# A change to a kernel

A Trainium2 kernel in raw Bass. Each change is traced through the code before it is run; then its result is given, and at the end why.

## The inputs

From the reference program:

~~~python
D_MODEL = 1024
BATCH = 1
SEQ = 256
DEPTH = 2
N_MIXERS = 2
N_MLA_LAYERS = (DEPTH + 1) // 2
N_SB_LAYERS = DEPTH // 2
BLOCK_Q = 128
EPS = 1e-6
MLA_HEADS = 8
MLA_Q_LORA = 384
MLA_KV_LORA = 256
MLA_NOPE = 128
MLA_ROPE = 64
MLA_V = 128
ROPE_THETA = 10000.0
POS_OFFSET_MAX = 4096
SB_HEADS = 8
SB_HEAD_DIM = D_MODEL // SB_HEADS
MEM_LEN = 256
MEM_HEADS = 4
MEM_HEAD_DIM = 128
D_FF = 4 * D_MODEL
NEG_BIG = -1e30
N_A_LAYERS = DEPTH // 2
N_B_LAYERS = DEPTH - N_A_LAYERS
ALPHA = (2.0 * DEPTH) ** 0.25
BETA = (8.0 * DEPTH) ** -0.25
LN_EPS = 1e-5
NEG_INF = -1e30
RET_HEADS = 4
RET_QK_DIM = D_MODEL // RET_HEADS
RET_V_DIM = 2 * D_MODEL // RET_HEADS
RET_CHUNK = 128
RET_IN = 2 * RET_HEADS * RET_QK_DIM + 2 * RET_HEADS * RET_V_DIM
NSA_HEADS = 16
NSA_GROUPS = 4
NSA_REP = NSA_HEADS // NSA_GROUPS
NSA_HEAD_DIM = D_MODEL // NSA_HEADS
N_BRANCH = 3
CMP_STRIDE = 16
CMP_LEN = 2 * CMP_STRIDE
CMP_HIDDEN = 256
SLC_BLOCK = 64
SLC_TOPK = 16
WINDOW = 512
Q_BLOCK = 128
def setup_inputs(seed=0):
    out = dict(first_inputs(seed))
    for name, value in second_inputs(seed + 1).items():
        if name != "x":
            out[name + "_2"] = value
    return out
def setup_inputs(seed=0):
    import zlib
    import numpy as np
    out = dict(_drawn_inputs(seed))
    spreads = {}
    factors = {'norm_mix': 3.725,
     'norm_cross': 8.0,
     'norm_mem': 7.554,
     'mla_g_q': 8.0,
     'mla_g_kv': 5.909,
     'ada_b_2': 3.32,
     'kv_ada_b_2': 29.213,
     'cmp_pe_2': 8.0,
     'cmp_b1_2': 62.566}
    for name, (base, spread) in spreads.items():
        noise = np.random.default_rng([zlib.crc32(name.encode()), seed]).standard_normal(out[name].shape)
        drawn = base * np.exp(spread * noise) if base else spread * noise
        out[name] = jnp.asarray(drawn.astype(out[name].dtype))
    for name, factor in factors.items():
        out[name] = (out[name] * factor).astype(out[name].dtype)
    return out
~~~

## The kernel

This version passes the check below. Parts that the changes do not touch are left out, as marked.

~~~python
import concourse.bass as bass
import numpy as np
from concourse import mybir
from contextlib import ExitStack
F32 = mybir.dt.float32
F32R = mybir.dt.float32r
I32 = mybir.dt.int32
U32 = mybir.dt.uint32
ALU = mybir.AluOpType
ACT = mybir.ActivationFunctionType
AX_X = mybir.AxisListType.X
P = 128
D = 1024
C = D // P
T = 256
TB = T // P
# ... lines 17 to 20 left out
MLA_H, Q_LORA, KV_LORA, NOPE, ROPE = 8, 384, 256, 128, 64
QC, KVC = Q_LORA // P, KV_LORA // P
SB_H, XA_H, HD = 8, 4, 128
# ... lines 24 to 28 left out
HC = PEER_H * 2
# ... lines 30 to 40 left out
HOT = 4
# ... lines 42 to 44 left out
BANKS = 4
# ... lines 46 to 49 left out
    for name, count in (("setup", 0), ("mla", 24), ("cross0", 6), ("mlp0", 16), ("sb", 8),
                        ("cross1", 6), ("mlp1", 16), ("retention", 16), ("groups", 12), ("route0", 18),
                        ("weigh0", T // 4), ("shared", 11), ("nsa", 9), ("route1", 18), ("weigh1", T // 4)):
# ... lines 53 to 55 left out
UNITS = first_units()
MODS = DEPTH * 48 + 16
def first_rows():
    start, n = {}, 0
    for name, count in (("mla", 4), ("cross0", 2), ("mlp0", FF), ("sb_values", C), ("sb", C), ("cross1", 2), ("mlp1", FF),
                        ("values", 2 * C), ("retention", 2 * C), ("experts0", P), ("compression", 4), ("nsa", 4), ("experts1", P)):
# ... lines 62 to 111 left out
    def up(self, k=1):
        self.n += k
        return self.n
def build(nc, I, out):
    with ExitStack() as ctx:
        def sb(name, shape, dt=F32):
            return ctx.enter_context(nc.sbuf_tensor(name, shape, dt))
        def sem(name):
            return ctx.enter_context(nc.semaphore(name))
        hT = sb("hT", [P, C, T])
        with ExitStack() as first_life:
            ring = first_life.enter_context(nc.sbuf_tensor("ring", [P, RING, PANEL], F32))
            xn = first_life.enter_context(nc.sbuf_tensor("xn", [P, C, T], F32))
# ... lines 125 to 128 left out
        x_high = sb("x_high", [P, C, T], F32R)
        x_low = sb("x_low", [P, C, T], F32R)
# ... lines 131 to 135 left out
        vecs = sb("vecs", [P, 3 * P])
        peT = sb("peT", [P, 2, CMP_LEN])
        mods = sb("mods", [P, MODS + 3 * C])
        shifts = mods[:, MODS:]
        cmp_w2 = sb("cmp_w2", [P, 2, 2, NSA_D])
        cmp_w2k = sb("cmp_w2k", [P, 2, 2, NSA_D])
        route = sb("route", [P, TB, 3, P])
# ... lines 143 to 147 left out
        std, rstd = spread[:, 0:2 * T], spread[:, 2 * T:4 * T]
# ... lines 149 to 161 left out
        V_MIX, V_CROSS, V_MEM, V_MLP, V_FINAL = 0, 16, 32, 48, 64
        V_GQ, V_GKV = 72, 75
        V_LNG, V_LNB, V_KVB, V_C = P, P + 32, P + 64, P + 80
        V_ADAB = 2 * P
        M_KV = 96
# ... lines 167 to 214 left out
        whole_x = sq[:, 0:C, :]
# ... lines 216 to 240 left out
        pqT = mem(HC, T)
        keysT = mem(HC, N_KEYS)
        score = [mem(HC, N_KEYS) for _ in range(TB)]
# ... lines 244 to 266 left out
        dve_step = sem("dve_step")
        act_step = sem("act_step")
        stats_done = sem("stats_done")
        mean_done = sem("mean_done")
        std_ready = sem("std_ready")
        centered = sem("centered")
# ... lines 273 to 278 stand in the diff
        ret_loaded = sem("ret_loaded")
        c_ready = sem("c_ready")
        trig_asked = sem("trig_asked")
        trig_ready = sem("trig_ready")
# ... lines 283 to 303 left out
        x_split = sem("x_split")
# ... lines 305 to 343 left out
        BANK_ORDER = (3, 0, 1, 2)
        def turned(b):
# ... lines 346 to 357 left out
        def _(sp):
# ... lines 359 to 362 left out
            def panels(count, issue, free):
                n0 = issued.n
                issued.up(count)
                looped = count >= 2 * RING and count % RING == 0
# ... lines 367 to 392 left out
            split, tile_freed = Count(), [None] * RING
# ... lines 394 to 429 left out
            sp.dma_start(hT[:, :, :], I["x"]).then_inc(x_loaded, 16)
            sp.dma_start(keep[:, :], I["keep_const"]).then_inc(const_loaded, 16)
            sp.dma_start(vecs[:, :], I["vectors"]).then_inc(vecs_loaded, 16)
# ... lines 433 to 483 left out
            def peer(l):
                column_tiles(I["peer_w_q_2"][l], 8)
                sp.wait_ge(unit_done, units.n - 7)
                sp.dma_start(keysT, I["peer_keys_2"][l]).then_inc(keys_loaded, 16)
                units.up(8)
                row_tiles(I["peer_u_2"][l], P)
                row_tiles(I["peer_v_2"][l], P)
                bare.up(P)
                units.up(2 + T // 4)
                panels_next()
# ... lines 494 to 547 left out
            for half in range(2):
                sp.wait_ge(out_ready, half + 1)
                sp.dma_start(out[:, 4 * half:4 * half + 4, :], hT[:, 4 * half:4 * half + 4, :]).then_inc(stored, 16)
            sp.wait_ge(stored, 32)
        @block.gpsimd
        def _(pool):
# ... lines 554 to 566 left out
        def _(pe):
            units, operands, loads = Count(), Count(), [0] * RING
            panels = Count()
            items, outs, hidden = Count(), Count(), Count()
            split, lifts, halved, earlies, cuts = Count(), Count(), Count(), Count(), Count()
# ... lines 572 to 585 left out
            def wait_operand():
                pe.wait_ge(operand_ready, operands.up())
# ... lines 588 to 637 left out
            def out_rows(count, src, dmas=1):
# ... lines 639 to 647 left out
                if count >= 2 * RING:
                    s0 = panels.n
# ... lines 650 to 656 left out
                    panels.up(count)
# ... lines 658 to 660 left out
            def column_products(dst, a, high, low, chunk_ready=None):
                pe.wait_ge(*high)
                for c in range(C):
                    if chunk_ready:
                        pe.wait_ge(*chunk_ready(c))
                    cols = w_high[:, a, c * P:(c + 1) * P]
                    nc.tensor.matmul(dst, cols, x_high[:, c, :], start=c == 0, stop=False)
                    nc.tensor.matmul(dst, cols, x_low[:, c, :], start=False, stop=False)
                pe.wait_ge(*low)
# ... lines 670 to 676 stand in the diff
                        q, a = k // 2, k % 2
# ... lines 678 to 691 stand in the diff
                units.up(count)
            def late_squares(to=7):
                for b in range(C // 2):
                    pe.wait_ge(h_squared, earlies.n * (C // 2) + b + 1)
# ... lines 696 to 698 left out
            def value_rows(first_bank, chunk_ready=None, beside=None):
                for k in range(C):
                    pe.wait_ge(high_ready, split.n + k + 1)
                    if chunk_ready:
                        pe.wait_ge(*chunk_ready(k))
                    for i, (x, w) in enumerate(((x_high, w_high), (x_low, w_high), (x_high, w_low))):
                        if i == 2:
                            pe.wait_ge(low_ready, split.n + k + 1)
# ... lines 707 to 712 left out
                    if beside:
                        beside(k)
                split.up(C)
            def split_token_rows(count):
                n0, m0, r0 = split.n, halved.n, cuts.n
                def tiles(j, opening=False):
                    for k in range(RING):
                        for half in range(2):
# ... lines 721 to 724 left out
                            for i, (x, w) in enumerate(((x_high, w_high), (x_low, w_high), (x_high, w_low))):
# ... lines 726 to 753 left out
            def attend(n, group, scores, turn, weigh, freed=(exp_done, 0)):
# ... lines 755 to 760 left out
                for i in range(n + 2):
                    if i + 1 < n:
                        begin(i + 1)
                    if 1 <= i <= n:
                        b = items.n + i - 1
                        pe.wait_ge(probs_ready, b + 1)
                        turn(i - 1, prob[:, b % 3, :], turned(b)).then_inc(probs_turned, 1)
# ... lines 768 to 892 left out
            def mla_weigh(p, *pT):
                for e in range(2):
                    cols = slice((2 * p + e) * HD, (2 * p + e + 1) * HD)
# ... lines 896 to 968 left out
            for g in range(2):
                for p in range(2):
# ... lines 971 to 973 left out
                    for e in range(2):
                        k = 2 * p + e
                        cols = slice((4 * g + k) * HD, (4 * g + k + 1) * HD)
                        nc.tensor.matmul(ps[:, 6 + p, e * T:(e + 1) * T], VT[:, 0, cols],
                                         sb_keep[:, 2 * g + p, e * T:(e + 1) * T], start=True, stop=True, skip_group_check=True)
                        mm = nc.tensor.matmul(ps[:, 6 + p, e * T + P:(e + 1) * T], VT[:, 1, cols],
# ... lines 980 to 987 left out
            def layer_norm(order=BANK_ORDER):
                for b in order:
                    wait_operand()
                    for c in (2 * b, 2 * b + 1):
                        mm = nc.tensor.matmul(ps[:, 7, 0:T], ones, hT[:, c, :], start=c == 2 * order[0],
                                              stop=c == 2 * order[-1] + 1)
                mm.then_inc(mean_done, 1)
                for b in range(C // 2):
                    pe.wait_ge(squared, norms.n * C // 2 + b + 1)
                    for c in (2 * b, 2 * b + 1):
                        mm = nc.tensor.matmul(ps[:, 7, 0:T], ones, sq[:, c, :], start=c == 0, stop=c == C - 1)
# ... lines 999 to 1006 stand in the diff
                    for i in range(4):
                        u = open_unit()
                        for k in range(4):
                            n = 4 * i + k
                            mm = nc.tensor.matmul(bank(u)[:, k * P:(k + 1) * P], pqT[:, n, b * P:(b + 1) * P],
# ... lines 1012 to 1014 left out
                t0, n0 = l * P, split.n
                u0 = UNITS[f"weigh{l}"]
# ... lines 1017 to 1037 left out
                for b in range(TB):
                    u = open_unit()
                    for k in range(3):
                        mm = nc.tensor.transpose(bank(u)[:, k * P:(k + 1) * P], route[:, b, k, :], ident)
# ... lines 1042 to 1091 left out
            pe.wait_ge(modulated, norms.n * C)
# ... lines 1093 to 1207 left out
        def _(act):
            stats, items, steps, relus = Count(), Count(), Count(), Count()
            split, pairs, row_highs, opens, halved = Count(), Count(), Count(), Count(), Count()
# ... lines 1211 to 1216 left out
            def exponentials(n, spans):
                a0, width = items.n, spans[-1][1]
                for i in range(n + 2):
                    if i >= 2:
                        a = a0 + i - 2
                        act.wait_ge(probs_turned, a + 1)
                        A(probT[:, a % 2, 0:width], turned(a)[:, 0:width], ACT.Copy).then_inc(turned_taken, 1)
                    if i < n:
                        a = a0 + i
                        act.wait_ge(exp_asked, a + 1)
                        for b, (lo, hi) in enumerate(spans):
                            ins = A(prob[:, a % 3, lo:hi], ps[:, 4 + a % 2, lo:hi], ACT.Exp,
                                    bias=small[:, 4 * (a % 2) + b:4 * (a % 2) + b + 1],
# ... lines 1230 to 1232 left out
            def pair_exponentials(n):
                a0 = items.n
                for i in range(n + 3):
# ... lines 1236 to 1239 left out
                    if i < n:
                        act.wait_ge(exp_asked, a0 + i + 1)
                        at = 4 * (i % 2)
                        for b, (lo, hi) in enumerate(CAUSAL_SPANS):
                            ins = A(prob_all[:, i % 4, lo:hi], pair_scores(i)[:, lo:hi], ACT.Exp,
                                    bias=small[:, at + b:at + b + 1], accum_out=small[:, at + 2 + b:at + 3 + b])
                        ins.then_inc(exp_done, 1)
                items.up(n)
            def cross_and_mlp(l, u0, rows0):
# ... lines 1249 to 1252 left out
                def opened(high):
                    act.wait_ge(panel_used, ROWS[f"cross{l}"] + 2)
                    high(0, 0, False)
                    for c in range(C):
                        act.wait_ge(h_ready, 2 * l * (C // 2) + c // 2 + 1)
                        A(x_high[:, c, :], hT[:, c, :], ACT.Copy,
                          scale=vecs[:, V_MLP + 8 * l + c:V_MLP + 8 * l + c + 1]).then_inc(x_rounded, 1)
                    high(1, 0, False)
                    for b in range(C // 2):
                        pair = slice(2 * b, 2 * b + 2)
                        A(sq[:, pair, :], hT[:, pair, :], ACT.Square).then_inc(h_squared, 1)
# ... lines 1264 to 1270 left out
            def high_columns(count, u0, tail=None, opened=None, first=None):
                n0, p0 = split.n, pairs.n
                def high(k, j, begun=True):
                    act.wait_ge(tile_loaded[k % RING], j * 32 + 16 * (n0 // RING + k // RING + 1))
                    if begun or k >= 2:
                        if k % 2 == 0:
                            act.wait_ge(tile_used, j * BANKS + (p0 + k // 2))
                        else:
                            act.wait_ge(unit_done, j * BANKS + (u0 + k // 2))
                    A(w_high[:, k % 2, :], tile_ring[:, k % RING, :], ACT.Copy).then_inc(high_ready, 1)
                def body(j, begun=True, ahead=True):
                    for q in range(BANKS):
                        for k in (2 * q + 2, 2 * q + 3):
                            if k < 2 * BANKS or ahead:
                                high(k, j, begun)
                        if first and not begun and q == 0:
                            first()
                        if tail:
                            tail(q, j, begun)
                if opened:
                    opened(high)
                else:
                    high(0, 0, False)
                    high(1, 0, False)
                n_it = count // BANKS
                body(0, False)
                if n_it > 2:
                    with act.Fori(1, n_it - 1) as j:
                        body(j)
                body(n_it - 1, ahead=False)
                split.up(2 * count)
                pairs.up(count)
            def token_rows(src, count, rows0, cleared):
                n0, r0, m0 = split.n, row_highs.n, halved.n
                def chunk(k, j):
                    A(x_high[:, k % RING, :], src[:, j * RING + k, :], ACT.Copy).then_inc(row_high, 1)
# ... lines 1307 to 1352 left out
            def behind_values(count, panel):
                def opened(high):
                    for k in range(2):
                        act.wait_ge(panel_used, panel + count - 1 + k)
                        high(k, 0, False)
                split.up(count)
                return opened
            def square_pairs(event):
                for b in range(C // 2):
                    act.wait_ge(h_ready, event * (C // 2) + b + 1)
                    pair = slice(2 * b, 2 * b + 2)
                    A(sq[:, pair, :], hT[:, pair, :], ACT.Square).then_inc(h_squared, 1)
# ... lines 1365 to 1367 left out
            for c in range(C):
                act.wait_ge(h_ready, C // 2 + c // 2 + 1)
                A(x_high[:, c, :], hT[:, c, :], ACT.Copy,
                  scale=vecs[:, V_MIX + 8 + c:V_MIX + 9 + c]).then_inc(x_rounded, 1)
# ... lines 1372 to 1379 left out
            high_columns(8, UNITS["sb"], opened=behind_values(C, panel))
            s0 = steps.up(8) - 8
            for i, b in enumerate(SB_ORDER):
# ... lines 1383 to 1388 left out
                A(sb_fail[:, b, :], sb_fail[:, b, :], ACT.Exp, scale=-1.0).then_inc(act_step, 1)
            for i, b in enumerate(SB_ORDER):
                act.wait_ge(act_step, s0 + i + i // 3 + 2)
                A(sb_fail[:, b, :], sb_fail[:, b, :], ACT.Ln, bias=1.0).then_inc(sb_logged, 1)
# ... lines 1393 to 1397 left out
            cross_and_mlp(1, UNITS["mlp1"], ROWS["mlp1"])
# ... lines 1399 to 1403 left out
            for c in range(C):
                act.wait_ge(final_normed, c + 1)
                for dst in (whole_x, x_high):
                    ins = A(dst[:, c, :], hT[:, c, :], ACT.Identity, bias=mods[:, c:c + 1], scale=mods[:, 8 + c:9 + c])
                ins.then_inc(final_shaped, 1)
                if c >= 3:
                    value_high(c - 1, panel)
            for k in range(C - 1, 2 * C):
                value_high(k, panel)
            norms = Count()
            def layer_norm(m=None, high=False):
                n = norms.up() - 1
                for b in range(C // 2):
                    act.wait_ge(centered, n * C // 2 + b + 1)
                    pair = slice(2 * b, 2 * b + 2)
                    A(sq[:, pair, :], hT[:, pair, :], ACT.Square).then_inc(squared, 1)
                deviation([D], eps_ln)
                if m is None:
# ... lines 1422 to 1431 stand in the diff
                t0, n0, u0 = l * P, split.n, UNITS[f"weigh{l}"]
                m0 = l * (2 + P - WEIGH_FROM) + 2
                def high(k, j, begun=True):
                    act.wait_ge(tile_loaded[k % RING], j * 16 + 16 * (n0 // RING + k // RING + 1))
                    if begun or k >= 2:
                        act.wait_ge(act_sums, j * RING + (t0 + k - 1))
                    A(w_high[:, k % 2, :], tile_ring[:, k % RING, :], ACT.Copy).then_inc(high_ready, 1)
# ... lines 1439 to 1445 left out
                def tiles(j):
                    for k in range(RING):
                        high(k + 2, j)
                        gelu(k, j)
                def rows_of(j, g):
                    own = range(HOT - ACT_ROWS[g % 2], HOT)
                    for k in own:
                        ins = A(hot_row[g % 2][:, k, :], iota, ACT.Abs,
                                bias=minus[:, 0, bass.ds(j * (2 * HOT * RING) + (HOT * g + k), 1)])
                    ins.then_inc(row_diff, 1)
                    act.wait_ge(row_diff, j * (2 * RING) + (l * T // HOT + g + 1))
                    for k in own:
                        tok_k = bass.ds(j * (2 * HOT * RING) + (HOT * g + k), 1)
                        ins = A(hot_row[g % 2][:, k, :], hot_row[g % 2][:, k, :], ACT.Relu, bias=slots[:, 2, tok_k],
                                scale=minus[:, 1, tok_k])
                    ins.then_inc(act_row_hot, 1)
                def weigh_tiles(j, ahead=True):
                    for k in range(RING):
                        high(WEIGH_FROM + k + 2, j)
# ... lines 1465 to 1469 left out
                act.wait_ge(unit_done, UNITS[f"route{l}"] + 8)
                for k in range(2):
                    high(k, 0, begun=False)
# ... lines 1473 to 1476 left out
                A(route[:, :, 2, :], route[:, :, 2, :], ACT.Exp).then_inc(pick_exp, 1)
# ... lines 1478 to 1486 left out
                for k in range(RING):
                    if k + 2 < RING:
                        high(P - RING + k + 2, 0)
                    gelu_apart(P - RING + k, 0)
                split.up(P)
                token_rows(gates, P, ROWS[f"experts{l}"], (gate_merged, m0 + P - WEIGH_FROM))
            high_columns(16, UNITS["retention"], opened=behind_values(2 * C, panel))
            act.wait_ge(unit_taken, UNITS["groups"])
            A(gT, gT, ACT.Silu).then_inc(silu_ready, 1)
            for h in range(RET_H):
                deviation([RET_DV], eps_ln)
            token_rows(oT, 2 * C, ROWS["retention"], (heads_ready, 1))
            layer_norm(24, high=True)
            peer(0)
            layer_norm(M_KV)
            for c in range(2):
                act.wait_ge(panel_used, ROWS["compression"] + 2 * (c + 1))
                A(hid_rows[:, c, :], ps[0:NSA_G * N_CMP, 4 + c, 0:CMP_HID], ACT.Gelu_apprx_tanh).then_inc(cmp_ready, 1)
            act.wait_ge(unit_taken, UNITS["nsa"] + 5)
            A(gate, gate, ACT.Sigmoid).then_inc(silu_ready, 1)
            act.wait_ge(pick_scored, 1)
            A(pick[:, :, :, 0:N_CMP], pick[:, :, :, 0:N_CMP], ACT.Exp).then_inc(pick_raised, 1)
            pair_exponentials(2 * NSA_H)
            opens.up()
            layer_norm(48 + 24, high=True)
            peer(1)
            layer_norm()
        @block.vector
        def _(v):
            units, steps, means, items, outs = (Count() for _ in range(5))
            operands, silus, picks = (Count() for _ in range(3))
            stds, bare, residuals = Count(), Count(), Count()
            split, row_highs, lifts, halved = Count(), Count(), Count(), Count()
            V = nc.vector
            def settle(k=1):
                v.wait_ge(dve_step, steps.up(k))
# ... lines 1523 to 1534 left out
            def copy_pair(dst):
                return lambda i, u: V.tensor_copy(dst[:, bass.ds(i * 2, 2), :], bank2(u))
            def copy_tokens(dst):
                return lambda i, u: V.tensor_copy(dst[:, :, bass.ds(i * 256, 256)], bank2(u))
            def low_columns(count, op, done=unit_done, taken=unit_taken, looped=True, beside=None, opened=None, first=None):
                n0, u0 = split.n, units.n
                def low(k, j):
                    v.wait_ge(high_ready, j * (2 * BANKS) + (n0 + k + 1))
                    V.tensor_tensor(w_low[:, k % 2, :], tile_ring[:, k % RING, :], w_high[:, k % 2, :].bitcast(F32),
                                    ALU.subtract).then_inc(low_ready, 1)
                def body(j, ahead=True, first=None):
                    for q in range(BANKS):
                        for k in (2 * q + 2, 2 * q + 3):
                            if k < 2 * BANKS or ahead:
                                low(k, j)
                        if first and q == 0:
                            first()
                        v.wait_ge(done, j * BANKS + (u0 + q + 1))
                        op(j * BANKS + q, u0 + q if looped else u0 + j * BANKS + q).then_inc(taken, 1)
                        if beside:
                            beside(q, j)
                if opened:
                    opened(low)
                else:
                    low(0, 0)
                    low(1, 0)
                n_it = count // BANKS
                if looped:
                    if first:
                        body(0, first=first)
                    with v.Fori(1 if first else 0, n_it - 1) as j:
                        body(j)
                else:
                    for j in range(n_it - 1):
                        body(j)
                body(n_it - 1, ahead=False)
                split.up(2 * count)
                units.up(count)
            def token_rows(src, count, beside=None):
                n0, r0, m0 = split.n, row_highs.n, halved.n
                def chunk(k, j):
                    v.wait_ge(row_high, j * RING + (r0 + k + 1))
                    V.tensor_tensor(x_low[:, k % RING, :], src[:, j * RING + k, :], x_high[:, k % RING, :].bitcast(F32),
                                    ALU.subtract).then_inc(x_cut, 1)
                def low(k, cols):
                    return V.tensor_tensor(w_low[:, k % 2, cols], tile_ring[:, k, cols], w_high[:, k % 2, cols].bitcast(F32),
                                           ALU.subtract)
                def body(j, ahead=True):
                    for k in range(RING):
                        v.wait_ge(half_high, j * RING + (m0 + k + 1))
                        low(k, slice(0, 512)).then_inc(half_low, 1)
                        v.wait_ge(high_ready, j * RING + (n0 + k + 1))
                        low(k, slice(512, D)).then_inc(low_ready, 1)
# ... lines 1588 to 1598 left out
            def lift_sums(panels):
                v.wait_ge(panel_used, bare.up(panels))
# ... lines 1601 to 1616 left out
            def value_low(k):
                n = split.n + k
                v.wait_ge(high_ready, n + 1)
                V.tensor_tensor(w_low[:, k % 2, :], tile_ring[:, n % RING, :], w_high[:, k % 2, :].bitcast(F32),
                                ALU.subtract).then_inc(low_ready, 1)
            def operand(ins):
                operands.up()
                return ins.then_inc(operand_ready, 1)
# ... lines 1625 to 1627 left out
            def rms_apply(dst, src, col, chunks=C):
                v.wait_ge(std_ready, stds.up())
                V.reciprocal(rstd[:, 0:T], std[:, 0:T]).then_inc(dve_step, 1)
# ... lines 1631 to 1635 left out
            def residual(panels):
                v.wait_ge(panel_used, bare.up(panels))
# ... lines 1638 to 1665 left out
            def lift_turned(i):
                b = items.n + i
                v.wait_ge(probs_turned, b + 1)
                V.tensor_copy(probT[:, b % 2, 0:3 * P], turned(b)[:, 0:3 * P]).then_inc(turned_taken, 1)
# ... lines 1670 to 1707 left out
            V.tensor_scalar(turns, turns, wide, None, ALU.add).then_inc(dve_step, 1)
            settle()
            V.tensor_scalar(turns, turns, -wide, None, ALU.add).then_inc(dve_step, 1)
# ... lines 1711 to 1714 left out
            for part in (c1, c2, c3):
                V.scalar_tensor_tensor(pos_f, turns, -part, pos_f, ALU.mult, ALU.add).then_inc(dve_step, 1)
# ... lines 1717 to 1720 left out
            V.scalar_tensor_tensor(trig[:, 0, :], pos_f, float(np.pi / 2), over, ALU.add, ALU.add).then_inc(dve_step, 1)
# ... lines 1722 to 1736 left out
            V.reciprocal(rstd[:, :], std[:, :]).then_inc(dve_step, 1)
# ... lines 1738 to 1744 left out
            for i in range(4):
                scale = float((NOPE + ROPE) ** -0.5)
# ... lines 1747 to 1764 left out
            for i in range(5):
# ... lines 1766 to 1777 left out
                ins = V.tensor_tensor(dst, dst, pe_tmp[:, 0:T], ALU.add)
# ... lines 1779 to 1781 left out
            operand(ins)
# ... lines 1783 to 1786 left out
            def modulation(a):
                m0 = made.n
                each = a * RING
                def beside(k, j):
                    for i in range(a):
# ... lines 1792 to 1794 left out
                        V.scalar_tensor_tensor(z, z, 1.0, c_wide, ALU.mult, ALU.mult,
                                               accum_out=mods[:, bass.ds(m, 1)]).then_inc(mod_used, 1)
                return beside
            def modulations():
                v.wait_ge(mod_used, MODS)
                V.tensor_tensor(mods[:, 0:M_KV], mods[:, 0:M_KV], vecs[:, V_ADAB:V_ADAB + M_KV], ALU.add).then_inc(dve_step, 1)
                V.tensor_tensor(mods[:, M_KV:MODS], mods[:, M_KV:MODS], vecs[:, V_KVB:V_KVB + 16], ALU.add).then_inc(dve_step, 1)
                settle(2)
                for m in (8, 32, 56, 80, M_KV + 8):
                    ins = V.tensor_scalar(mods[:, m:m + 8], mods[:, m:m + 8], 1.0, None, ALU.add)
                ins.then_inc(dve_step, 1)
                settle()
                after = [(n, m, slice(n * C, (n + 1) * C)) for n, m in enumerate((24, M_KV, 48 + 24))]
                for n, m, cols in after:
                    ins = V.tensor_tensor(shifts[:, cols], vecs[:, V_LNB + 8 * n:V_LNB + 8 * n + 8], mods[:, m + 8:m + 16], ALU.mult)
# ... lines 1810 to 1816 stand in the diff
                square(hT[:, :, :])
                take(2, copy_pair(KT))
                operand(rms_apply(xn, hT, V_CROSS + 8 * l))
                take(2, copy_tokens(VT))
                take(2, scaled_pair(QT, float(HD ** -0.5)))
                softmax_heads(XA_H, FULL_SPANS)
                assert units.n == UNITS[f"mlp{l}"]
                u0 = units.n
                def opened(low):
                    v.wait_ge(panel_used, bare.up(2))
                    def pair_of(b):
                        pair = hT[:, 2 * b:2 * b + 2, :]
                        V.tensor_tensor(pair, ps[:, 4 + b, :].rearrange("p (a t) -> p a t", t=T), pair,
                                        ALU.add).then_inc(h_ready, 1)
                    def x_low_of(c):
                        v.wait_ge(x_rounded, 2 * l * C + c + 1)
                        V.scalar_tensor_tensor(x_low[:, c, :], hT[:, c, :], vecs[:, V_MLP + 8 * l + c:V_MLP + 8 * l + c + 1],
                                               x_high[:, c, :].bitcast(F32), ALU.mult, ALU.subtract).then_inc(x_split, 1)
                    pair_of(0)
                    low(0, 0)
                    for b in range(1, C // 2):
                        pair_of(b)
                        x_low_of(2 * b - 2)
                        x_low_of(2 * b - 1)
                    x_low_of(C - 2)
                    x_low_of(C - 1)
                    low(1, 0)
                def scale_ready():
                    v.wait_ge(std_ready, stds.up())
                    V.reciprocal(rstd[:, 0:T], std[:, 0:T]).then_inc(dve_step, 1)
                    settle()
                per_token = rstd[:, 0:T].unsqueeze(1).broadcast_to([P, 2, T])
# ... lines 1849 to 1864 left out
            def sb_x_low(c):
                v.wait_ge(x_rounded, C + c + 1)
                V.scalar_tensor_tensor(x_low[:, c, :], hT[:, c, :], vecs[:, V_MIX + 8 + c:V_MIX + 9 + c],
                                       x_high[:, c, :].bitcast(F32), ALU.mult, ALU.subtract).then_inc(x_split, 1)
# ... lines 1869 to 1903 left out
            for i, b in enumerate(SB_ORDER):
# ... lines 1905 to 1909 left out
                V.scalar_tensor_tensor(sb_fail[:, b, :], sb_keep[:, b, :], 2.0, ps[:, b, :],
                                       ALU.mult, ALU.subtract).then_inc(sb_folded, 1)
            for i, b in enumerate(SB_ORDER):
                v.wait_ge(sb_logged, i + 1)
                if b >= 4:
                    ins = V.scalar_tensor_tensor(sb_fail[:, b, :], ps[:, b, :], 0.0, sb_fail[:, b, :], ALU.max, ALU.add)
                else:
                    ins = V.tensor_tensor(sb_fail[:, b, :], sb_keep[:, b, :], sb_fail[:, b, :], ALU.add)
# ... lines 1918 to 1928 left out
            V.reciprocal(rstd[:, 0:T], std[:, 0:T]).then_inc(dve_step, 1)
            settle()
            def final_norm(c):
                V.scalar_tensor_tensor(hT[:, c, :], hT[:, c, :], vecs[:, V_FINAL + c:V_FINAL + c + 1], rstd[:, 0:T],
                                       ALU.mult, ALU.mult).then_inc(final_normed, 1)
            def final_low(c):
                v.wait_ge(final_shaped, c + 1)
                V.tensor_tensor(x_low[:, c, :], whole_x[:, c, :], x_high[:, c, :].bitcast(F32), ALU.subtract).then_inc(x_split, 1)
# ... lines 1937 to 1943 left out
                    value_low(c - 1)
            value_low(C - 1)
            def modulate(m, dst=xn):
                for c in range(C):
# ... lines 1948 to 1954 stand in the diff
                    lift_sums(panels)
                else:
                    v.wait_ge(panel_used, bare.up(panels))
                for b in range(4) if turned else BANK_ORDER:
                    if turned and b % 2 == 0:
                        v.wait_ge(sums_turned, 2 * lifts.n + b // 2 - 1)
                    for c in (2 * b, 2 * b + 1):
                        ins = V.scalar_tensor_tensor(hT[:, c, :], ps[:, b if turned else 4 + b, (c % 2) * T:(c % 2 + 1) * T],
                                                     mods[:, g + c:g + c + 1], hT[:, c, :], ALU.mult, ALU.add)
                    operand(ins)
                v.wait_ge(operand_ready, operands.n)
                v.wait_ge(mean_done, means.up())
                V.tensor_scalar(rstd[:, T:2 * T], ps[:, 7, 0:T], 1.0 / D, None, ALU.mult).then_inc(dve_step, 1)
                settle()
                mean = rstd[:, T:2 * T].unsqueeze(1).broadcast_to([P, 2, T])
                for b in range(C // 2):
                    pair = hT[:, 2 * b:2 * b + 2, :]
                    V.tensor_tensor(pair, pair, mean, ALU.subtract).then_inc(centered, 1)
# ... lines 1973 to 1997 stand in the diff
                    V.tensor_tensor(w_low[:, k % 2, :], tile_ring[:, k % RING, :], w_high[:, k % 2, :].bitcast(F32),
                                    ALU.subtract).then_inc(low_ready, 1)
                def tile():
                    low(tiles.up() - 1)
# ... lines 2002 to 2004 left out
                for _ in range(2):
# ... lines 2006 to 2031 left out
                for b in range(TB):
# ... lines 2033 to 2035 left out
                    for part in range(2):
                        hs = slice(PEER_H // 2 * part, PEER_H // 2 * (part + 1))
                        V.tensor_tensor(comb[:, hs, :].rearrange("p h (a b) -> p h a b", b=TOPK),
                                        pairs[:, hs, 0, :].unsqueeze(3).broadcast_to([P, PEER_H // 2, TOPK, TOPK]),
                                        pairs[:, hs, 1, :].unsqueeze(2).broadcast_to([P, PEER_H // 2, TOPK, TOPK]),
                                        ALU.add).then_inc(dve_step, 1)
# ... lines 2042 to 2051 left out
                    for c in range(2):
                        idx = top_i.rearrange("p (h c) k -> p h c k", c=2)[:, :, c, :]
                        for part in range(2):
# ... lines 2055 to 2066 left out
                            V.tensor_reduce(route[:, b, c, P // 2 * part:P // 2 * (part + 1)], own, AX_X, ALU.add).then_inc(dve_step, 1)
# ... lines 2068 to 2091 left out
                V.tensor_reduce(total, w, AX_X, ALU.add).then_inc(dve_step, 1)
# ... lines 2093 to 2108 left out
                def rows_of(j, g):
                    t = j * (2 * HOT * RING) + HOT * g
                    cols = slots[:, 1, bass.ds(t, HOT)].unsqueeze(2).broadcast_to([P, HOT, P])
# ... lines 2112 to 2182 left out
            def lift_behind(low):
                low(0, 0)
                lift_side(1)
                low(1, 0)
            low_columns(16, rotated_or_gate, looped=False, opened=lift_behind)
            for h in range(RET_H):
                take(1, lambda _, u: V.tensor_tensor(probT[:, 0, 0:3 * P], bank(u)[:, 0:3 * P], decay[:, h, :], ALU.mult))
                take(2, lambda i, u: V.tensor_copy(oT[:, 4 * h + 2 * i:4 * h + 2 * i + 2, :], bank2(u)))
            v.wait_ge(unit_taken, units.n)
            for h in range(RET_H):
                own = oT[:, 4 * h:4 * h + 4, :]
                v.wait_ge(mean_done, means.up())
                ins = V.tensor_scalar(rstd[:, (h % 2) * T:(h % 2 + 1) * T], ps[:, 7, 0:T], 1.0 / RET_DV, None, ALU.mult)
                if h < RET_H - 1:
                    operand(ins)
# ... lines 2198 to 2201 left out
                V.tensor_tensor(own, own, rstd[:, (h % 2) * T:(h % 2 + 1) * T].unsqueeze(1).broadcast_to([P, 4, T]),
                                ALU.subtract).then_inc(dve_step, 1)
# ... lines 2204 to 2206 left out
            for h in range(RET_H):
                own = oT[:, 4 * h:4 * h + 4, :]
                v.wait_ge(std_ready, stds.up())
                V.reciprocal(rstd[:, 0:T], std[:, 0:T]).then_inc(dve_step, 1)
# ... lines 2211 to 2213 left out
                V.tensor_tensor(own, own, rstd[:, 0:T].unsqueeze(1).broadcast_to([P, 4, T]), ALU.mult).then_inc(dve_step, 1)
                settle()
                ins = V.tensor_tensor(own, own, gT[:, 4 * h:4 * h + 4, :], ALU.mult)
                if h < RET_H - 1:
                    ins.then_inc(dve_step, 1)
# ... lines 2219 to 2227 stand in the diff
                take(2, lambda i, u: V.tensor_copy(raw[:, c, 2 * i:2 * i + 2, :], bank2(u)))
            for kT, vt in ((kT_slc, v_slc), (kT_win, v_win)):
                take(1, lambda i, u: V.tensor_copy(kT, bank2(u)))
                take(1, lambda i, u: V.tensor_copy(vt, bank2(u)))
            v.wait_ge(unit_taken, units.n)
            v.wait_ge(pe_loaded, 64)
            for c in range(2):
                for g in range(NSA_G):
                    for odd in range(2):
                        half = slice(odd * NSA_D, (odd + 1) * NSA_D)
                        mine = g // 2 * 2 + (g % 2 ^ odd)
                        for part in range(2):
# ... lines 2240 to 2242 left out
                            ins = V.tensor_tensor(
                                blk[half, c, at // 2:at // 2 + CMP_STRIDE // 2, g * N_CMP:(g + 1) * N_CMP], src[:, odd, :, :],
                                pe_term.unsqueeze(2).broadcast_to([NSA_D, CMP_STRIDE // 2, N_CMP]), ALU.add)
            operand(ins)
# ... lines 2247 to 2257 left out
            operand(modulate(48))
# ... lines 2259 to 2263 left out
            take(2, lambda i, u: V.tensor_tensor(
                slot[:, :, 8 * i:8 * i + 8, :],
                bank(u)[:, 0:TB * 8 * N_CMP].rearrange("p (b h n) -> p b h n", b=TB, n=N_CMP), open_to, ALU.add))
# ... lines 2267 to 2269 left out
            V.tensor_tensor(slot, slot, pick_top.unsqueeze(3).broadcast_to(wide), ALU.subtract).then_inc(pick_scored, 1)
            v.wait_ge(pick_raised, 1)
            V.tensor_reduce(pick_sum, slot, AX_X, ALU.add).then_inc(dve_step, 1)
# ... lines 2273 to 2286 left out
            take(2, copy_pair(pickT))
            def nsa_gate(i):
                pair, e, kind = i // 4, i % 2, i // 2 % 2
# ... lines 2290 to 2298 stand in the diff
         "xa_w_o", "mlp_w_in", "mlp_w_out", "c_2", "ada_b_2", "ln_g_2", "ln_b_2", "ret_w_in_2",
         "ret_w_o_2", "kv_ada_b_2", "nsa_w_kv_2", "cmp_pe_2", "cmp_w1_2", "cmp_b1_2", "cmp_w2_2",
         "nsa_w_in_2", "nsa_w_o_2", "peer_w_q_2", "peer_keys_2", "peer_u_2", "peer_v_2"]
def laid_out(inputs):
# ... lines 2303 to 2317 left out
    turned = [inputs["ada_w_2"][0].T, inputs["ada_w_2"][1].T, inputs["kv_ada_w_2"].T]
    arrays["mod_w"] = np.ascontiguousarray(np.concatenate(turned, axis=0))
# ... lines 2320 to 2332 left out
~~~

## The check

Each version is built for the chip and then run in the instruction-level simulator with its race detector on. The run must end, and the outputs must be finite and agree with the reference within bounds. A version can fail by a data race, a semaphore race, a deadlock, NaN or inf, wrong values, a read of memory that it has not written, or a refusal by the build. The simulator fills memory that was never written with NaN and refuses most reads of bytes that still belong to an earlier tile. The race detector takes semaphore waits and drains, with what follows from them, as order. Queue order serves between TensorE's matmuls and transposes, except in the row-tile case below; on another engine it does not order a compute instruction's write after an earlier compute instruction's read, whatever the distance. It also counts as data races, when nothing orders them, two engines on one PSUM bank and 32-partition quadrant, reads included; two matmuls from different row tiles of one tiling mode into one bank and quadrant; and two Pool instructions in which different Q7 cores both read or both write the same 16 partitions, the cores being counted from each operand's start partition. A wait on an engine's compute instruction covers its earlier compute instructions. Most reads of SBUF or PSUM bytes last written under another tensor's name are refused, padding included.

## Change 1, to the kernel above

~~~diff
--- before.py
+++ after.py
@@ -273,6 +273,7 @@
         squared = sem("squared")
         normed = sem("normed")
         modulated = sem("modulated")
+        ln_cut = sem("ln_cut")
         mod_loaded = [sem(f"mod_loaded{s}") for s in range(RING)]
         mod_used = sem("mod_used")
         c_loaded = sem("c_loaded")
@@ -670,7 +671,7 @@
                 for c in range(C):
                     mm = nc.tensor.matmul(dst, w_low[:, a, c * P:(c + 1) * P], x_high[:, c, :], start=False, stop=c == C - 1)
                 return mm
-            def split_columns(count, early=None):
+            def split_columns(count, early=None, split_chunk=None):
                 n0, u0 = split.n, units.n
                 def four_units(j, early=None):
                     for k in range(2 * BANKS):
@@ -678,14 +679,14 @@
                         if a == 0:
                             pe.wait_ge(unit_taken, j * BANKS + (u0 + q - BANKS + 1))
                         at = j * (2 * BANKS) + (n0 + k + 1)
-                        chunk_ready = early and k == 0 and (lambda c: (x_split, earlies.n * C + c + 1))
+                        chunk_ready = early and k == 0 and (split_chunk or (lambda c: (x_split, earlies.n * C + c + 1)))
                         column_products(ps[:, (u0 + q) % BANKS, a * T:(a + 1) * T], a, (high_ready, at), (low_ready, at),
                                         chunk_ready).then_inc((tile_used, unit_done)[a], 1)
-                        if early and k == 1:
+                        if early and k == 1 and not split_chunk:
                             early()
                 if early:
                     four_units(0, early)
-                    earlies.up()
+                    earlies.up(0 if split_chunk else 1)
                 with pe.Fori(1 if early else 0, count // BANKS) as j:
                     four_units(j)
                 split.up(2 * count)
@@ -999,8 +1000,7 @@
                 mm.then_inc(stats_done, 1)
                 norms.up()
             def peer(l):
-                wait_operand()
-                split_columns(8)
+                split_columns(8, early=True, split_chunk=lambda c: (ln_cut, l * C + c + 1))
                 pe.wait_ge(keys_loaded, 16 * (l + 1))
                 all_taken()
                 for b in range(TB):
@@ -1422,10 +1422,11 @@
                     return
                 for c in range(C):
                     act.wait_ge(normed, n * C + c + 1)
-                    by = dict(bias=shifts[:, n * C + c:n * C + c + 1], scale=mods[:, m + 8 + c:m + 9 + c])
-                    ins = A((whole_x if high else xn)[:, c, :], hT[:, c, :], ACT.Identity, **by)
+                    shift = shifts[:, n * C + c:n * C + c + 1]
                     if high:
-                        ins = A(x_high[:, c, :], hT[:, c, :], ACT.Identity, **by)
+                        ins = A(x_high[:, c, :], whole_x[:, c, :], ACT.Identity, bias=shift)
+                    else:
+                        ins = A(xn[:, c, :], hT[:, c, :], ACT.Identity, bias=shift, scale=mods[:, m + 8 + c:m + 9 + c])
                     ins.then_inc(modulated, 1)
             def peer(l):
                 high_columns(8, UNITS[f"route{l}"])
@@ -1810,7 +1811,10 @@
                 ins.then_inc(dve_step, 1)
                 settle()
                 for n, m, cols in after:
-                    ins = V.tensor_tensor(shifts[:, cols], shifts[:, cols], mods[:, m:m + 8], ALU.add)
+                    V.tensor_tensor(shifts[:, cols], shifts[:, cols], mods[:, m:m + 8], ALU.add)
+                for n, m, _ in after[0::2]:
+                    ins = V.tensor_tensor(mods[:, m + 8:m + 16], mods[:, m + 8:m + 16],
+                                          vecs[:, V_LNG + 8 * n:V_LNG + 8 * n + 8], ALU.mult)
                 ins.then_inc(dve_step, 1)
                 settle()
             def cross_and_mlp(l):
@@ -1948,7 +1952,35 @@
                     ins = V.tensor_scalar(dst[:, c, :], hT[:, c, :], mods[:, m + 8 + c:m + 9 + c], mods[:, m + c:m + c + 1],
                                           ALU.mult, ALU.add)
                 return ins
-            def layer_norm(g, n, panels, high=False, turned=False):
+            def normed_chunk(n, c):
+                return V.scalar_tensor_tensor(hT[:, c, :], hT[:, c, :], vecs[:, V_LNG + 8 * n + c:V_LNG + 8 * n + c + 1],
+                                              rstd[:, 0:T], ALU.mult, ALU.mult)
+            def shifted_chunk(n, c):
+                return V.tensor_scalar(hT[:, c, :], hT[:, c, :], vecs[:, V_LNB + 8 * n + c:V_LNB + 8 * n + c + 1],
+                                       None, ALU.add)
+            def split_norm(n, m):
+                def shaped(c):
+                    V.scalar_tensor_tensor(whole_x[:, c, :], hT[:, c, :], mods[:, m + 8 + c:m + 9 + c], rstd[:, 0:T],
+                                           ALU.mult, ALU.mult).then_inc(normed, 1)
+                def opened(low):
+                    shaped(0)
+                    shaped(1)
+                    for c in range(C):
+                        if c + 2 < C:
+                            shaped(c + 2)
+                        v.wait_ge(modulated, n * C + c + 1)
+                        V.scalar_tensor_tensor(x_low[:, c, :], whole_x[:, c, :], shifts[:, n * C + c:n * C + c + 1],
+                                               x_high[:, c, :].bitcast(F32), ALU.add, ALU.subtract).then_inc(ln_cut, 1)
+                        if c == 4:
+                            low(0, 0)
+                    low(1, 0)
+                def whole_chunk(q, j):
+                    c = j * BANKS + q
+                    normed_chunk(n, c).then_inc(dve_step, 1)
+                    settle()
+                    shifted_chunk(n, c)
+                return opened, whole_chunk
+            def layer_norm(g, n, panels, split=False, turned=False):
                 V.tensor_scalar(hT[:, :, :], hT[:, :, :], ALPHA, None, ALU.mult).then_inc(dve_step, 1)
                 settle()
                 if turned:
@@ -1973,25 +2005,22 @@
                 v.wait_ge(std_ready, stds.up())
                 V.reciprocal(rstd[:, 0:T], std[:, 0:T]).then_inc(dve_step, 1)
                 settle()
+                if split:
+                    return
                 for c in range(C):
-                    V.scalar_tensor_tensor(hT[:, c, :], hT[:, c, :], vecs[:, V_LNG + 8 * n + c:V_LNG + 8 * n + c + 1],
-                                           rstd[:, 0:T], ALU.mult, ALU.mult).then_inc(normed, 1)
+                    normed_chunk(n, c).then_inc(normed, 1)
                 if n < 3:
                     for c in range(C):
                         v.wait_ge(modulated, n * C + c + 1)
-                        if high:
-                            ins = V.tensor_tensor(x_low[:, c, :], whole_x[:, c, :], x_high[:, c, :].bitcast(F32), ALU.subtract)
-                    if high:
-                        operand(ins)
                 v.wait_ge(normed, n * C + C)
                 for c in range(C):
-                    ins = V.tensor_scalar(hT[:, c, :], hT[:, c, :], vecs[:, V_LNB + 8 * n + c:V_LNB + 8 * n + c + 1],
-                                          None, ALU.add)
+                    ins = shifted_chunk(n, c)
                     if n == 3 and c % 4 == 3:
                         ins.then_inc(out_ready, 1)
                 return ins
-            def peer(l):
-                low_columns(8, copy_pair(pqT))
+            def peer(l, norm):
+                opened, whole_chunk = norm
+                low_columns(8, copy_pair(pqT), looped=False, opened=opened, beside=whole_chunk)
                 n0, tiles = split.n, Count()
                 def low(k, j=0):
                     v.wait_ge(high_ready, j * RING + (n0 + k + 1))
@@ -2219,9 +2248,8 @@
                     settle()
             ins.then_inc(heads_ready, 1)
             token_rows(oT, 2 * C)
-            layer_norm(16, 0, 2 * C, high=True, turned=True).then_inc(dve_step, 1)
-            settle()
-            peer(0)
+            layer_norm(16, 0, 2 * C, split=True, turned=True)
+            peer(0, split_norm(0, 24))
             layer_norm(40, 1, P, turned=True).then_inc(dve_step, 1)
             settle()
             for c in range(2):
@@ -2290,9 +2318,8 @@
                 at = 3 * (8 * (pair // 4) + 4 * e + pair % 4) + 1 + kind
                 return lambda b: gate[:, b, at:at + 1]
             attend_pairs(2 * NSA_H, nsa_gate, 7, 4, lambda k: V.tensor_copy(oT[:, k, :], ps[:, 7, (k % 2) * T:(k % 2 + 1) * T]))
-            layer_norm(48 + 16, 2, 4, high=True).then_inc(dve_step, 1)
-            settle()
-            peer(1)
+            layer_norm(48 + 16, 2, 4, split=True)
+            peer(1, split_norm(2, 48 + 24))
             layer_norm(48 + 40, 3, P, turned=True)
 NAMES = ["x", "mem", "positions", "norm_mix", "norm_cross", "norm_mem", "norm_mlp", "norm_final", "mla_w_dkv",
          "mla_g_q", "mla_g_kv", "mla_w_uq", "mla_w_ukv", "mla_w_o", "sb_w_qkv", "sb_w_o", "xa_w_q", "xa_w_kv",
~~~

### Trace

1. The hunks, in order.
   - A semaphore `ln_cut` is added.
   - PE `split_columns` gains `split_chunk`. It replaces the `x_split` chunk wait, skips the `early()` call and adds 0 to `earlies`.
   - PE `peer` drops `wait_operand()` and waits per chunk on `ln_cut` at `l * C + c + 1`.
   - ACT `layer_norm` with `high` now makes `x_high` from `whole_x` plus `shifts`; the other branch still makes `xn`.
   - The DVE modulation setup multiplies `mods[:, m + 8:m + 16]` by the norm gain for `after[0::2]`.
   - DVE gains `normed_chunk`, `shifted_chunk` and `split_norm` (`shaped`, `opened`, `whole_chunk`).
   - DVE `layer_norm` returns early under `split`. DVE `peer` passes `opened` and `beside` to `low_columns`, with `looped=False`. Two call sites change.

2. Setup of the scales. `after` holds (0, 24), (1, 96), (2, 72), so `[0::2]` picks n = 0 and 2, columns 32:40 and 80:88. Does anything else read those columns with the old meaning? The gates start at 16, 40, 64 and 88. `modulate(48)` uses 48:64, and the final norm's shaping uses 0:16. ACT still reads the n = 1 scale at 104:112, which is not multiplied. The `shifts` product that read `mods[m + 8]` unmultiplied lies before a `then_inc(dve_step, 1)` and `settle()`, so the in-place write is ordered after that read. The closing `ins.then_inc(dve_step, 1)` with `settle()` covers both loops. The algebra also holds: (h·rstd·g)(1+s) + (b(1+s)+shift) equals `whole_x + shifts`.

3. Operand counts. The old `operand(ins)` inside `if high` and the old `wait_operand()` in PE `peer` disappear together, one on each side, so `operands` stays matched. `ln_cut` grows by 8 per peer: PE waits for 1..8 at l = 0 and 9..16 at l = 1, and DVE's `opened` raises it eight times per call. `normed` still rises by 8 per norm, through `shaped` for n = 0 and 2 and through `normed_chunk` for n = 1 and 3. `modulated` keeps 8 per norm for n = 0, 1, 2. The totals agree; the order remains to be run.

4. Buffers before the first trip. `shaped` writes `whole_x`, which is `sq[:, 0:C, :]`. PE read `sq` for the squared sums and ended with `stats_done`. The DVE then passes `v.wait_ge(std_ready, stds.up())`, which in the passing kernel follows ACT's `deviation` (the body is left out). The reciprocal is settled before `return`. The operands of `shaped` are `hT`, a [P,1] scalar from `mods` and `rstd`, all SBUF at partition 0, which is legal for VectorE.

5. PE and ACT around the opening. On PE, `column_products` first does `pe.wait_ge(*high)` and then waits for the chunks. On ACT the program is `layer_norm(24, high=True)` followed by `peer(0)`, whose first act is `high_columns(8, UNITS[f"route{l}"])` without `opened`. Therefore `high(0, 0, False)`, which carries `.then_inc(high_ready, 1)`, is issued only after the whole loop `for c in range(C): act.wait_ge(normed, n * C + c + 1)`. For n = 0 its last wait needs `normed` ≥ 8.

6. The DVE `opened` by hand for n = 0, C = 8.
   - Before the loop: `shaped(0)`, `shaped(1)`; `normed` reaches 2.
   - c = 0: `shaped(2)`, wait `modulated` ≥ 1, `ln_cut` = 1.
   - c = 1: `shaped(3)`; `normed` 4, `ln_cut` 2.
   - c = 2: `shaped(4)`; `normed` 5, `ln_cut` 3.
   - c = 3: `shaped(5)`; `normed` 6, `ln_cut` 4.
   - c = 4: `shaped(6)`; `normed` 7, wait `modulated` ≥ 5, `ln_cut` 5. Then `if c == 4: low(0, 0)`.
   - c = 5 would issue `shaped(7)`, the eighth `normed`.

7. Can `low(0, 0)` pass at c = 4? In `low_columns` it begins with `v.wait_ge(high_ready, j * (2 * BANKS) + (n0 + k + 1))`, that is `high_ready` ≥ n0 + 1. The first increment past n0 is ACT's `high(0, 0, False)` of step 5. ACT can finish chunks 0 to 6 with `normed` = 7 and then stands at `act.wait_ge(normed, 8)`. The eighth increment comes from `shaped(7)`, which the DVE issues only after `low(0, 0)`. The DVE waits on ACT and ACT waits on the DVE.

8. Could `high_ready` already exceed n0, or `normed` already exceed 7? The preceding ACT `token_rows(oT, 2 * C, ...)` produces the highs of its own panels, and `split.n` on DVE and PE counts the same tiles in the waits `n0 + k + 1`. A surplus would let `low` read `w_high` before its write, so the counts are exact. `normed` is raised by nothing before n = 0. VectorE and ScalarE are strict FIFO by the Trainium skill's PSUM page, so neither engine reaches its later instruction past its blocked wait. PE cannot help: it is at `pe.wait_ge(*high)` for the same `high_ready`. The cycle holds on every schedule.

9. Remaining places, briefly. `looped=False` with count 8 gives `body(0)` and `body(1)`, so `whole_chunk` covers c = 0..7 once. Its `normed_chunk` is settled before `shifted_chunk`. `unit_done` orders it after `ln_cut`, so the reads of `hT` by `shaped` are past. PE's `Fori(1, 2)` is the form that an early count of 8 takes. `earlies.up(0)` adds nothing, which suits a path that uses no `x_split`. No build refusal shows among these operands.

10. Weighing. Arithmetic, counts and operand legality close. The placement of `low(0, 0)` at c == 4, one chunk before `shaped(7)`, closes a cycle with ACT's in-order stream. It is certain and is met at the first peer layer, before any of the later new accesses. The forecast is that the run stops there: DVE waiting on `high_ready`, ACT on `normed`, PE on `high_ready`.

Verdict before the run: it deadlocks (chance of passing: 3 in 100).

### Result

The version deadlocked.

~~~text
DeadlockException: Deadlock detected!
simulate(): machine quiescent with 20 timeline(s) still parked — deadlock:
  core 0 I-13449: parked on SemWait { wait: SyncWait { sync_type: semaphore, id: 184, ant_name: Some("high_ready"), wait_mode: sem_ge_imm, wait_value: Some(225), wait_reg: None }, receive_overhead_ns: 7 }
  core 0 I-16317: parked on SemWait { wait: SyncWait { sync_type: semaphore, id: 96, ant_name: Some("barrier_Pool_Activation_PE_DVE_SP_gather"), wait_mode: sem_ge_imm, wait_value: Some(4), wait_reg: None }, receive_overhead_ns: 8 }
  core 0 I-16360: parked on SemWait { wait: SyncWait { sync_type: semaphore, id: 185, ant_name: Some("low_ready"), wait_mode: sem_ge_reg, wait_value: None, wait_reg: Some("SP_tmp_729") }, receive_overhead_ns: 0 }
[cut]
~~~

## Trying a fix

Step 7 found it. The message's `high_ready` wait for 225 fits `n0 + 1`, likely the DVE's in `low(0, 0)`; the cut message names no engine. A repair can issue `shaped(7)`, the eighth `normed`, before that call. The earliest such chunk is c == 5; both norms share `opened`.

~~~diff
--- before.py
+++ after.py
@@ -1972,5 +1972,5 @@
                         V.scalar_tensor_tensor(x_low[:, c, :], whole_x[:, c, :], shifts[:, n * C + c:n * C + c + 1],
                                                x_high[:, c, :].bitcast(F32), ALU.add, ALU.subtract).then_inc(ln_cut, 1)
-                        if c == 4:
+                        if c == 5:
                             low(0, 0)
                     low(1, 0)
~~~

At c == 5 the DVE has issued `shaped(7)`, so ACT can finish both remaining chunks and reach `high(0, 0, False)`. PE then takes the high tile and waits for `ln_cut`, which the DVE raises without PE. No count changes. What remains is what the deadlock hid: `rstd` now lives through the first units, and `whole_x` or `pqT` might share its storage in left-out lines. The orders that can be traced all close, so passing is likely. Chance of passing: 85 in 100.

The patched version passed the check.

The run confirms that with `low(0, 0)` at c == 5 the check passes; the patched version was not run on a chip. The patch cures the fault: the eighth `normed` now precedes the wait. It gives up only one chunk of lead for `low(0, 0)`; the rest of the change stands. Placing the call after the loop, beside `low(1, 0)`, would also cure it. The forecast's storage-sharing worry was a guess at left-out lines.

## Why change 1 failed

The rule comes from the code: a wait cannot be met if its increment is queued behind a wait that needs the waiter's own later increment. Before the change, DVE's `layer_norm` issued its whole gain loop before `peer` reached its first `low`, and that protected the order.

A chip would hang too (not run). The waits are ordinary semaphore waits, and the hang guide of the Trainium skill lists unsatisfiable waits as a cause.

The trace in hindsight. Steps 5 to 8 decided it: ACT's order, the count at c = 4, and the absence of a surplus.

Step 4's order through `deviation` rests on a left-out body, as it said. The failing run alone did not reach the accesses that step 9 clears. The patched version passed with them in place, for both peers, so the check bears out the step's reading there.

To carry over. When a wait is moved into the middle of a producer loop, count what that loop has signalled so far and compare it with everything the awaited engine must pass, in its own issue order, before it can answer.
